# A change to a kernel

A Trainium2 kernel in Tile for eight cores. Each change is traced through the code before it is run; then its result is given, and at the end why.

## The inputs

From the reference program:

~~~python
D_MODEL = 1024
BATCH = 1
SEQ = 512
DEPTH = 1
HEAD_DIM = 64
N_ATT_HEADS = (D_MODEL // 2) // HEAD_DIM
N_RWKV_HEADS = (D_MODEL // 2) // HEAD_DIM
ATT_W = N_ATT_HEADS * HEAD_DIM
RWKV_W = N_RWKV_HEADS * HEAD_DIM
MIX_W = ATT_W + RWKV_W
GRID_W = 64
WIN_H = 8
WIN_W = 16
ROWS_PER_BLOCK = 2
D_DECAY_LORA = 64
D_AAA_LORA = 64
D_GATE_LORA = 128
N_DIR = 2
SHIFT_W = 3 * RWKV_W + N_DIR * D_DECAY_LORA + N_DIR * D_AAA_LORA + D_GATE_LORA
IN_PROJ_W = 3 * ATT_W + SHIFT_W
N_EXPERTS = 32
TOP_K = 4
D_EXPERT = D_MODEL
SWIGLU_ALPHA = 1.702
SWIGLU_LIMIT = 7.0
EXPERT_BLOCK = 128
RMS_EPS = 1e-5
GN_EPS = 64e-5
kernel_name = "hybrid_na2d_birwkv7_moe_block"
_drawn_inputs = setup_float32
def setup_float32(seed: int = 0) -> dict:
    key = jax.random.key(0)
    ks = jax.random.split(key, 32)
    L, D, C = DEPTH, D_MODEL, RWKV_W
    nrm = lambda k, s, sc: jax.random.normal(k, s, jnp.float32) * sc
    return {
        "x": nrm(ks[0], (BATCH, SEQ, D), 1.0),
        "norm1_w": 1.0 + nrm(ks[1], (L, D), 0.05),
        "w_in": nrm(ks[2], (L, D, IN_PROJ_W), D ** -0.5),
        "attn_rpb": nrm(ks[3], (L, N_ATT_HEADS, 2 * WIN_H - 1, 2 * WIN_W - 1), 0.1),
        "attn_norm_w": 1.0 + nrm(ks[4], (L, ATT_W), 0.05),
        "rwkv_mu_prev": jax.random.uniform(ks[5], (L, SHIFT_W), jnp.float32, 0.0, 0.5),
        "rwkv_mu_next": jax.random.uniform(ks[6], (L, SHIFT_W), jnp.float32, 0.0, 0.5),
        "rwkv_w0": nrm(ks[7], (L, N_DIR, C), 0.5),
        "rwkv_w2": nrm(ks[8], (L, N_DIR, D_DECAY_LORA, C), 0.1),
        "rwkv_a0": nrm(ks[9], (L, N_DIR, C), 0.5),
        "rwkv_a2": nrm(ks[10], (L, N_DIR, D_AAA_LORA, C), 0.1),
        "rwkv_g2": nrm(ks[11], (L, D_GATE_LORA, C), D_GATE_LORA ** -0.5),
        "rwkv_k_k": 0.85 + nrm(ks[12], (L, C), 0.05),
        "rwkv_k_a": 1.0 + nrm(ks[13], (L, C), 0.05),
        "rwkv_r_k": nrm(ks[14], (L, N_RWKV_HEADS, HEAD_DIM), 0.1),
        "rwkv_ln_w": 1.0 + nrm(ks[15], (L, C), 0.05),
        "rwkv_ln_b": nrm(ks[16], (L, C), 0.01),
        "w_o": nrm(ks[17], (L, MIX_W, D), MIX_W ** -0.5),
        "norm2_w": 1.0 + nrm(ks[18], (L, D), 0.05),
        "router_w": nrm(ks[19], (L, D, N_EXPERTS), D ** -0.5),
        "router_b": nrm(ks[20], (L, N_EXPERTS), 0.01),
        "expert_w_up": nrm(ks[21], (L, N_EXPERTS, D, 2 * D_EXPERT), D ** -0.5),
        "expert_b_up": nrm(ks[22], (L, N_EXPERTS, 2 * D_EXPERT), 0.01),
        "expert_w_down": nrm(ks[23], (L, N_EXPERTS, D_EXPERT, D), D_EXPERT ** -0.5),
        "expert_b_down": nrm(ks[24], (L, N_EXPERTS, D), 0.01),
        "final_norm_w": 1.0 + nrm(ks[25], (D,), 0.05),
    }
def setup_float32(seed=0):
    import zlib
    import numpy as np
    out = dict(_drawn_inputs(seed))
    spreads = {}
    factors = {'rwkv_ln_b': 7.773, 'expert_b_up': 8.0, 'expert_b_down': 8.0}
    for name, (base, spread) in spreads.items():
        noise = np.random.default_rng([zlib.crc32(name.encode()), seed]).standard_normal(out[name].shape)
        drawn = base * np.exp(spread * noise) if base else spread * noise
        out[name] = __import__('jax').numpy.asarray(drawn.astype(out[name].dtype))
    for name, factor in factors.items():
        out[name] = (out[name] * factor).astype(out[name].dtype)
    return out
def setup_inputs():
    return {k: jnp.asarray(v).astype(jnp.bfloat16) for k, v in setup_float32(0).items()}
~~~

## The kernel

This version passes the check below. Parts that the changes do not touch are left out, as marked.

~~~python
import math
import numpy as np
import concourse.bass as bass
from concourse import mybir
from concourse.kernels.custom_comms.mesh import tile_mesh_einops_device
BF = mybir.dt.bfloat16
F16 = mybir.dt.float16
F32 = mybir.dt.float32
I32 = mybir.dt.int32
U32 = mybir.dt.uint32
ALU = mybir.AluOpType
AF = mybir.ActivationFunctionType
AX = mybir.AxisListType
RG = [list(range(8))]
ALL = ("core_a", "core_b", "hbm")
NEG = -30000.0
SLOTS = 128
def input_shard_spec():
    return {
        "attn_rpb": (None, ALL, None, None),
        "rwkv_w0": (None, None, ALL),
        "rwkv_w2": (None, None, None, ALL),
# ... lines 23 to 40 left out
    il = ((f <= p) & same(64)).astype(np.float32)
    iu = ((f >= p) & same(64)).astype(np.float32)
# ... lines 43 to 45 left out
    ident = np.eye(128, dtype=np.float32)
    colw = np.zeros((128, 64), np.float32)
# ... lines 48 to 74 left out
def kernel(tc, ins, outs):
    nc = tc.nc
    V, S, T, G = nc.vector, nc.scalar, nc.tensor, nc.gpsimd
# ... lines 78 to 81 left out
    bpad = nc.dram_tensor("rpb_pad", [16, 128], BF)
    flip = [0]
    def evac(o, i, scale=None, eng=None):
        e = eng
        if e is None:
            flip[0] ^= 1
            e = "v" if flip[0] else "s"
        if e == "v":
            if scale is None:
                return V.tensor_copy(o, i)
            return V.tensor_scalar(out=o, in0=i, scalar1=float(scale), scalar2=None, op0=ALU.mult)
        if scale is None:
            return S.copy(o, i)
        return S.activation(o, i, AF.Copy, scale=float(scale))
    wpool = tc.alloc_tile_pool(name="wts", bufs=25)
    keep = tc.alloc_tile_pool(name="keep", bufs=1)
    psum = tc.alloc_tile_pool(name="psum", bufs=5, space=bass.MemoryType.PSUM)
    psat = tc.alloc_tile_pool(name="psat", bufs=1, space=bass.MemoryType.PSUM)
    def ps(dt=F32, tag="bank"):
        return (psum if tag == "bank" else psat).tile([128, 512 if dt == F32 else 1024], dt, name=tag, tag=tag)
    cst = keep.tile([128, carr.shape[1]], F16, name="cst")
    ident = cst[:, 0:128]
    cc = lambda k: cst[:, coff[k][0]:coff[k][0] + coff[k][1]]
    bc4 = lambda a: a.unsqueeze(1).to_broadcast([128, 4, 128])
    ph1 = tc.alloc_tile_pool(name="ph1", bufs=1)
    SD = nc.sync.dma_start
    SD(out=cst[:, 0:128], in_=cdram[:, 0:128])
    xts = [wpool.tile([128, 2, 1024], BF, name="wp", tag="w") for _ in range(2)]
    for i in range(4):
        SD(out=xts[i // 2][:, i % 2, :], in_=xin[i * 128:(i + 1) * 128, :])
    rows0 = ph1.tile([8, 128], BF, name="rows0")
    SD(out=rows0[:], in_=ins["norm1_w"][0].rearrange("(a b) -> a b", a=8))
    GD = nc.gpsimd.dma_start
    rows = ph1.tile([15, 128], BF, name="rows")
    V.memset(rows[:], 0.0)
    w0row = ph1.tile([1, 128], BF, name="w0row")
    for nm, r0 in (("rwkv_mu_prev", 0), ("rwkv_mu_next", 5)):
# ... lines 119 to 121 left out
    for nm, r in (("rwkv_k_k", 12), ("rwkv_k_a", 13), ("rwkv_r_k", 14)):
# ... lines 123 to 125 left out
    W = ins["w_in"][0]
    wlo = [wpool.tile([128, 4, 384], BF, name="wlo", tag="w") for _ in range(2)]
    for q in range(2):
        SD(out=wlo[q][:], in_=W[q * 512:(q + 1) * 512, 3072:3456].rearrange("(kt p) c -> p kt c", p=128))
    for nm, r0 in (("rwkv_mu_prev", 0), ("rwkv_mu_next", 5)):
# ... lines 131 to 134 left out
    wrk = wpool.tile([128, 8, 128], BF, name="wrk", tag="w")
    wgrp = wpool.tile([128, 8, 4, 64], BF, name="wp", tag="w")
# ... lines 137 to 141 left out
    w2bd = ph1.tile([128, 128], BF, name="w2bd")
    a2bd = ph1.tile([128, 128], BF, name="a2bd")
# ... lines 144 to 149 left out
    g2 = ph1.tile([128, 64], BF, name="g2")
    SD(out=g2[:], in_=ins["rwkv_g2"][0])
    lnw = ph1.tile([128, 64], BF, name="lnw")
    lnb = ph1.tile([128, 64], BF, name="lnb")
# ... lines 154 to 156 left out
    for q in range(4):
        t = wpool.tile([128, 2, 1024], BF, name="wp", tag="w")
# ... lines 159 to 161 left out
    xm = keep.tile([128, 1024], BF, name="xm")
    SD(out=xm[64:128, :], in_=xin[bass.ds(pid_s * 64, 64), :])
    n2w = keep.tile([64, 1024], BF, name="n2w")
    SD(out=n2w[:], in_=ins["norm2_w"][:, :].to_broadcast([64, 1024]))
    rw = keep.tile([128, 8, 32], BF, name="rw")
    SD(out=rw[:], in_=ins["router_w"][0].rearrange("(kt p) e -> p kt e", p=128))
    rb = keep.tile([64, 32], BF, name="rb")
    SD(out=rb[:], in_=ins["router_b"][:, :].to_broadcast([64, 32]))
    bd = keep.tile([32, 1024], BF, name="bd")
    SD(out=bd[:], in_=ins["expert_b_down"][0])
    bu_r = keep.tile([64, 128], BF, name="bu_r")
    SD(out=bu_r[:], in_=ins["expert_b_up"][0].rearrange("e (t c) -> (e t) c", c=128))
    anr = keep.tile([8, 64], BF, name="anr")
    SD(out=anr[:], in_=ins["attn_norm_w"][0].rearrange("(r c) -> r c", r=8))
    idb = keep.tile([128, 128], BF, name="idb")
# ... lines 177 to 179 left out
    n1v = ph1.tile([128, 8], F32, name="n1v")
    V.tensor_copy(n1v[:], pv0[:, 0:8])
    rp = ph1.tile([16, 128], BF, name="rp")
    V.memset(rp[:], 0.0)
    g2b = ph1.tile([128, 16, 64], BF, name="g2b")
    V.memset(g2b[:], 0.0)
    def warm(n, lhs=None, w=128, rhs=None):
        t = ps(tag="tp")
        for _ in range(n):
            T.matmul(t[0:(lhs if lhs is not None else ident).shape[-1], 0:w], lhsT=ident if lhs is None else lhs,
                     rhs=ident if rhs is None else rhs, start=True, stop=True)
    warm(28)
    xnTs = [wpool.tile([128, 4, 512], F16, name="wp", tag="w") for _ in range(2)]
    ss = ph1.tile([128, 4], F32, name="ss")
    rs = ph1.tile([128, 4], F32, name="rs")
    half = keep.tile([128, 4], F32, name="half")
    V.memset(half[:], -0.5)
    xsl, ptl, pws = {}, {}, []
    def nA(i):
        junk = ph1.tile([128, 1024], BF, name="junk", tag="raw", bufs=4)
        S.activation(junk[:], xts[i // 2][:, i % 2, :], AF.Square, accum_out=ss[:, i:i + 1])
        V.tensor_scalar(out=rs[:, i:i + 1], in0=ss[:, i:i + 1], scalar1=1.0 / 1024, scalar2=1e-5, op0=ALU.mult, op1=ALU.add)
        pws.append(G.tensor_tensor(out=rs[:, i:i + 1], in0=rs[:, i:i + 1], in1=half[:, 0:1], op=ALU.pow))
    def nB(i):
        xsl[i] = ph1.tile([128, 1024], F16, name="xs", tag="raw", bufs=4)
        V.tensor_scalar(out=xsl[i][:], in0=xts[i // 2][:, i % 2, :], scalar1=rs[:, i:i + 1], scalar2=None, op0=ALU.mult)
        ptl[i] = ps(F16)
        for kt in range(8):
            T.transpose(ptl[i][:, kt * 128:(kt + 1) * 128], xsl[i][:, kt * 128:(kt + 1) * 128], ident)
    def nC(i):
        pt = ptl[i]
        tsl = slice(i * 128, (i + 1) * 128)
        V.tensor_tensor(out=xnTs[0][:, :, tsl], in0=pt[:, 0:512].rearrange("p (k t) -> p k t", k=4),
                        in1=n1v[:, 0:4].unsqueeze(2).to_broadcast([128, 4, 128]), op=ALU.mult)
        V.tensor_tensor(out=xnTs[1][:, 0, tsl], in0=pt[:, 512:640], in1=n1v[:, 4:5].to_broadcast([128, 128]), op=ALU.mult)
        for kt in range(5, 8):
            S.activation(xnTs[1][:, kt - 4, tsl], pt[:, kt * 128:(kt + 1) * 128], AF.Copy, scale=n1v[:, kt:kt + 1])
    with tc.manual_schedule(engines={mybir.EngineType.DVE, mybir.EngineType.Activation, mybir.EngineType.PE}):
        nA(0)
        nA(1)
# ... lines 220 to 229 left out
    pw = pws[-1]
    with tc.issue_after(pw.ins):
        G.dma_start(out=rp[0:15, 48:79], in_=ins["attn_rpb"][0, 0])
        G.dma_start(out=bpad[:, :], in_=rp[:])
        bt = bpad[:, :]
        def toep(row0, nrow):
            base = bt[row0:row0 + nrow, 0:64]
            return bass.AP(tensor=base.tensor, offset=base.offset, ap=[[1, 64], [128, nrow], [1, 64]])
        G.dma_start(out=g2b[0:64, 0:15, :], in_=toep(0, 15))
        G.dma_start(out=g2b[64:128, 1:16, :], in_=toep(0, 15))
    def padded(name):
        t = ph1.tile([128, 514], F16, name=name)
        V.memset(t[:, 0:1], 0.0)
        V.memset(t[:, 513:514], 0.0)
        return t
    def proj_half(pt, lhs, h):
        hs = slice(h * 256, h * 256 + 256)
        for kt in range(8):
            T.matmul(pt[:, hs], lhsT=lhs(kt), rhs=xnTs[kt // 4][:, kt % 4, hs], start=(kt == 0), stop=(kt == 7))
    def proj(lhs):
        pt = ps()
        for kt in range(8):
            T.matmul(pt[:], lhsT=lhs(kt), rhs=xnTs[kt // 4][:, kt % 4, :], start=(kt == 0), stop=(kt == 7))
        return pt
    def shift(t, g, rows_=slice(0, 128)):
        sp = ps()
        for j, o in enumerate((1, 0, 2)):
            T.matmul(sp[:], lhsT=diag[rows_, g, j, :], rhs=t[rows_, o:o + 512], start=(j == 0), stop=(j == 2))
        return sp
    E = ph1.tile
    l_dw = lambda kt: wlo[kt // 4][:, kt % 4, 0:128]
    l_da = lambda kt: wlo[kt // 4][:, kt % 4, 128:256]
    l_dg = lambda kt: wlo[kt // 4][:, kt % 4, 256:384]
    l_rk = lambda kt: wrk[:, kt, :]
    l_qv = lambda kt: wgrp[:, kt, 0:2, :].rearrange("p a c -> p (a c)")
    l_kv = lambda kt: wgrp[:, kt, 2:4, :].rearrange("p a c -> p (a c)")
    one_r = keep.tile([128, 128], BF, name="one_r")
    V.memset(one_r[:], 1.0)
# ... lines 268 to 270 left out
    diag = ph1.tile([128, 5, 3, 128], F16, name="diag")
    def mkdiag(g):
        for j, col in enumerate((c0[:, g:g + 1], vec(g), vec(5 + g))):
            V.tensor_scalar(out=diag[:, g, j, :], in0=cc("dup") if g == 0 else ident, scalar1=col, scalar2=None, op0=ALU.mult)
    with tc.manual_schedule(engines={mybir.EngineType.PE, mybir.EngineType.DVE, mybir.EngineType.Activation}):
        pv = ps(BF)
        T.transpose(pv[:, 0:15], rows[:], idb[0:15, 0:15])
        vecs = ph1.tile([128, 16], F32, name="vecs")
        V.tensor_copy(vecs[:, 0:15], pv[:, 0:15])
        vec = lambda r: vecs[:, r:r + 1]
        c0 = ph1.tile([128, 5], F32, name="c0")
        V.tensor_tensor(out=c0[:], in0=vecs[:, 0:5], in1=vecs[:, 5:10], op=ALU.add)
        V.tensor_scalar(out=c0[:], in0=c0[:], scalar1=-1.0, scalar2=1.0, op0=ALU.mult, op1=ALU.add)
        hvec = ph1.tile([128, 3], F32, name="hvec")
        V.tensor_scalar(out=hvec[:, 0:2], in0=vecs[:, 10:12], scalar1=0.5, scalar2=None, op0=ALU.mult)
        V.tensor_scalar(out=hvec[:, 2:3], in0=vec(13), scalar1=-1.0, scalar2=1.0, op0=ALU.mult, op1=ALU.add)
        KK, KA = 12, 13
        rk16 = ph1.tile([128, 1], F16, name="rk16")
        V.tensor_copy(rk16[:], vec(14))
        p_dw, p_rk = ps(), ps()
        proj_half(p_dw, l_dw, 0)
        proj_half(p_rk, l_rk, 0)
        proj_half(p_dw, l_dw, 1)
        t_dw = padded("pdw")
        V.tensor_copy(t_dw[:, 1:513], p_dw[:])
        mkdiag(2)
        proj_half(p_rk, l_rk, 1)
        prk_t = padded("prk_t")
        S.copy(prk_t[:, 1:513], p_rk[:])
        dwp = shift(t_dw, 2)
        mkdiag(0)
        tdw = E([128, 512], F16, name="tdw", tag="q1")
        S.activation(tdw[:], dwp[:], AF.Tanh)
        p_da = ps()
        proj_half(p_da, l_da, 0)
        wps = ps()
        for i in range(4):
            ts = slice(i * 128, (i + 1) * 128)
            T.matmul(wps[:, ts], lhsT=tdw[:, ts], rhs=w2bd[:], start=True, stop=False)
            T.matmul(wps[:, ts], lhsT=one_r[0:1, :], rhs=w0row[:], start=False, stop=True)
        tw = E([128, 4, 128], F16, name="tw")
        S.activation(tw[:].rearrange("p a c -> p (a c)"), wps[:], AF.Tanh, scale=0.5)
        kp = shift(prk_t, 0, slice(64, 128))
        lwt = E([128, 4, 128], F16, name="lwt")
        V.tensor_scalar(out=lwt[:], in0=tw[:], scalar1=al, scalar2=al, op0=ALU.mult, op1=ALU.add)
        kk0 = E([128, 512], F16, name="kk0", tag="q6")
        S.activation(kk0[:], kp[:], AF.Copy, scale=vec(KK))
        sq = E([64, 512], BF, name="sq")
        V.tensor_tensor(out=sq[:], in0=kk0[0:64, :], in1=kk0[0:64, :], op=ALU.mult)
        proj_half(p_da, l_da, 1)
        t_da = padded("pda")
        V.tensor_copy(t_da[:, 1:513], p_da[:])
        ssp = ps()
        for i in range(4):
            T.matmul(ssp[:, i:i + 1], lhsT=sq[:, i * 128:(i + 1) * 128], rhs=one_r[0:64, 0:1], start=True, stop=True)
        rnt = E([128, 4], F32, name="rnt")
        V.tensor_scalar(out=rnt[:], in0=ssp[:, 0:4], scalar1=1e-24, scalar2=None, op0=ALU.max)
        rpow = G.tensor_tensor(out=rnt[:], in0=rnt[:], in1=half[:], op=ALU.pow)
        cums, cprs = ps(), ps()
        for o, mk_ in ((cums, ("iu", "il")), (cprs, ("su", "sl"))):
            for z in range(2):
                zs = slice(z * 64, z * 64 + 64)
                for i in range(4):
                    T.matmul(o[zs, i * 128:(i + 1) * 128], lhsT=lwt[:, i, zs], rhs=cc(mk_[z]), start=True, stop=True)
        mkdiag(3)
        dap = shift(t_da, 3)
        e1 = E([128, 512], F32, name="e1", tag="e1")
        e2 = E([128, 512], F32, name="e2", tag="e2")
        e3 = E([128, 512], F32, name="e3")
        S.activation(e3[:], cums[:], AF.Exp, scale=-1.0)
        S.activation(e2[:], cprs[:], AF.Exp)
        da = E([128, 512], F16, name="da", tag="q2")
        V.tensor_copy(da[:], dap[:])
        araw = ps()
        T.matmul(araw[:], lhsT=a2bd[:], rhs=da[:], start=True, stop=True)
        dr = E([128, 4, 128], F32, name="dr", tag="raw", bufs=4)
        for i in range(4):
            V.tensor_scalar(out=dr[:, i, :], in0=ident, scalar1=rnt[:, i:i + 1], scalar2=None, op0=ALU.mult)
        ta = E([128, 512], F16, name="ta", tag="q3")
        S.activation(ta[:], araw[:], AF.Tanh, bias=hvec[:, 1:2], scale=0.5)
        kf = E([128, 512], F16, name="kf", tag="q5")
        S.copy(kf[:], kp[:])
        S.activation(e1[:], cums[:], AF.Exp)
        rnp = ps()
        T.matmul(rnp[:], lhsT=ones32[:], rhs=dr[:].rearrange("p a c -> p (a c)"), start=True, stop=True)
        aa = E([128, 512], F16, name="aa")
        V.tensor_scalar(out=aa[:], in0=ta[:], scalar1=0.5, scalar2=0.5, op0=ALU.mult, op1=ALU.add)
        kkn = E([128, 512], F16, name="kkn")
        V.tensor_tensor(out=kkn[:], in0=rnp[:], in1=kk0[:], op=ALU.mult)
        akk = E([128, 512], F16, name="akk")
        V.tensor_tensor(out=akk[:], in0=kkn[:], in1=aa[:], op=ALU.mult)
        At = E([128, 512], BF, name="At")
        Bt = E([128, 512], BF, name="Bt")
        Kt = E([128, 512], BF, name="Kt")
        Rt = E([128, 512], BF, name="Rt")
        V.tensor_tensor(out=Bt[:], in0=akk[:], in1=e3[:], op=ALU.mult)
        V.tensor_tensor(out=At[:], in0=kkn[:], in1=e2[:], op=ALU.mult)
        p_qv = proj(l_qv)
        p_kv = proj(l_kv)
        rpj = shift(prk_t, 0, slice(0, 64))
        rf = E([128, 512], F16, name="rf", tag="rf")
        S.copy(rf[:], rpj[:])
    with tc.issue_after(rpow.ins):
        biasm = ph1.tile([128, 16, 64], F16, name="biasm")
        colw = cc("colw").unsqueeze(1).to_broadcast([128, 16, 64])
        G.tensor_tensor(out=biasm[:], in0=g2b[:], in1=colw, op=ALU.mult)
        negm = ph1.tile([128, 64], F16, name="negm")
        G.tensor_scalar(out=negm[:], in0=cc("colw"), scalar1=-NEG, scalar2=NEG, op0=ALU.mult, op1=ALU.add)
        G.tensor_tensor(out=biasm[:], in0=biasm[:], in1=negm[:].unsqueeze(1).to_broadcast([128, 16, 64]), op=ALU.add)
    p_dg = proj(l_dg)
    t_dg = padded("pdg")
    S.copy(t_dg[:, 1:513], p_dg[:])
    mkdiag(4)
    mkdiag(1)
    dgp = shift(t_dg, 4)
    sg = E([128, 512], F16, name="sg")
    S.activation(sg[:], dgp[:], AF.Tanh, scale=0.5)
    G.tensor_scalar(out=sg[:], in0=sg[:], scalar1=0.5, scalar2=0.5, op0=ALU.mult, op1=ALU.add)
    pq = p_qv
    qT = E([128, 512], F16, name="qT")
    V.memset(qT[64:128, :], 0.0)
    S.activation(qT[0:64, :], pq[0:64, :], AF.Copy, scale=0.125)
    pvr = padded("pvr")
    V.memset(pvr[0:64, :], 0.0)
    V.tensor_copy(pvr[64:128, 1:513], pq[64:128, :])
    pk = p_kv
    kv = E([128, 512], F16, name="kv")
    S.copy(kv[:], pk[:])
    vps = ps()
    for i in range(4):
        for j, o in enumerate((1, 0, 2)):
            T.matmul(vps[:, i * 64:(i + 1) * 64], lhsT=pvr[:, i * 128 + o:i * 128 + o + 128],
                     rhs=diag[:, 1, j, 64:128], start=(j == 0), stop=(j == 2))
        T.matmul(vps[:, 256 + i * 64:256 + (i + 1) * 64], lhsT=kv[:, i * 128:(i + 1) * 128],
                 rhs=ident[:, 64:128], start=True, stop=True)
    vt = E([128, 8, 64], F16, name="vt")
    S.copy(vt[:], vps[:].rearrange("p (a c) -> p a c", c=64))
    vr = vt[:, 0:4, :]
    va = vt[:, 4:8, :]
    gps = ps()
    for i in range(4):
        T.matmul(gps[:, i * 64:(i + 1) * 64], lhsT=sg[:, i * 128:(i + 1) * 128], rhs=g2[:], start=True, stop=True)
    gt = E([128, 4, 64], F16, name="gt")
    evac(gt[:], gps[:, 0:256].rearrange("p (a c) -> p a c", c=64), eng="s")
    t1 = E([128, 512], F16, name="t1", tag="q1")
    V.tensor_scalar(out=t1[:], in0=aa[:], scalar1=vec(KA), scalar2=hvec[:, 2:3], op0=ALU.mult, op1=ALU.add)
    kd = E([128, 512], F16, name="kd", tag="q2")
    V.tensor_tensor(out=kd[:], in0=kf[:], in1=t1[:], op=ALU.mult)
    V.tensor_tensor(out=Kt[:], in0=kd[:], in1=e3[:], op=ALU.mult)
    V.tensor_tensor(out=Rt[:], in0=rf[:], in1=e1[:], op=ALU.mult)
    prk = E([128, 512], F16, name="prk", tag="q3")
    G.tensor_tensor(out=prk[:], in0=rf[:], in1=kd[:], op=ALU.mult)
    cps = ps()
    for i in range(4):
        T.matmul(cps[:, i:i + 1], lhsT=prk[:, i * 128:(i + 1) * 128], rhs=rk16[:], start=True, stop=True)
    coef = E([128, 4], F32, name="coef")
    V.tensor_copy(coef[:], cps[:, 0:4])
    D = E([128, 8], F32, name="D")
    V.tensor_copy(D[0:64, :], e1[0:64, :].rearrange("p (c t) -> p c t", t=64)[:, :, 63])
    V.tensor_copy(D[64:128, :], e1[64:128, :].rearrange("p (c t) -> p c t", t=64)[:, :, 0])
    Db = D[:].unsqueeze(2).to_broadcast([128, 8, 64])
    Bh = E([128, 512], F16, name="Bh", tag="q4")
    Kh = E([128, 512], F16, name="Kh", tag="q5")
    v8 = lambda t: t[:].rearrange("p (c t) -> p c t", t=64)
    G.tensor_tensor(out=v8(Bh), in0=v8(Bt), in1=Db, op=ALU.mult)
    G.tensor_tensor(out=v8(Kh), in0=v8(Kt), in1=Db, op=ALU.mult)
    idd = E([128, 64], F16, name="idd")
    V.tensor_copy(idd[0:64, :], ident[0:64, 0:64])
    V.tensor_copy(idd[64:128, :], ident[64:128, 64:128])
    dD = E([128, 8, 64], F32, name="dD", tag="e2")
    G.tensor_tensor(out=dD[:], in0=idd[:].unsqueeze(1).to_broadcast([128, 8, 64]), in1=Db, op=ALU.mult)
    A16 = E([128, 512], F16, name="A16", tag="q6")
    G.tensor_tensor(out=A16[:], in0=kkn[:], in1=e2[:], op=ALU.mult)
    pb = ps(F16)
    pa = ps(F16)
    for i in range(4):
        ts = slice(i * 128, (i + 1) * 128)
        T.transpose(pb[:, ts], Bh[:, ts], ident)
        T.transpose(pb[:, 512 + i * 128:512 + (i + 1) * 128], Kh[:, ts], ident)
        T.transpose(pa[:, ts], A16[:, ts], ident)
    BKt = E([128, 2, 4, 128], F16, name="BKt")
    evac(BKt[:].rearrange("p a b c -> p (a b c)"), pb[:], eng="s")
    RHS = [E([128, 4, 128], F16, name=f"RHS{z}") for z in range(2)]
    pav = pa[:, 0:512].rearrange("p (a c) -> p a c", a=4)
    for z in range(2):
        evac(RHS[z][:, :, 0:64], pav[:, :, z * 64:z * 64 + 64])
    def gram(l, r, z):
        zs = slice(z * 64, z * 64 + 64)
        pt = ps()
        for i in range(4):
            ts = slice(i * 128, (i + 1) * 128)
            T.matmul(pt[:, ts], lhsT=l[zs, ts], rhs=r[zs, ts], start=True, stop=True)
        return pt
    def mk(name, z):
        tag = {"U": "L", "nW": "N", "Vc": "P"}.get(name) or (name[0] if name[0] in "NLYP" and name[1].isdigit() else None)
        if tag:
            return E([128, 512], F16, name=f"{name}{z}", tag=f"{tag}{z}", bufs=1 if tag == "P" else 2)
        return E([128, 512], F16, name=f"{name}{z}")
    def masked(o, p_, m):
        V.tensor_tensor(out=o[:].rearrange("p (a c) -> p a c", a=4), in0=p_[:].rearrange("p (a c) -> p a c", a=4),
                        in1=bc4(cc(m)), op=ALU.mult)
    def raw_copy(p_):
        raw = E([128, 512], F32, name="raw", tag="raw", bufs=4)
        S.copy(raw[:], p_[:])
        return raw
    def pmask(o, p_, m, raw=None):
        raw = raw or raw_copy(p_)
        G.tensor_tensor(out=o[:].rearrange("p (a c) -> p a c", a=4), in0=raw[:].rearrange("p (a c) -> p a c", a=4),
                        in1=bc4(cc(m)), op=ALU.mult)
    st = [{}, {}]
    for z in range(2):
        s = st[z]
        lo, up = ("sl", "su") if z == 0 else ("su", "sl")
        n_p = gram(Bt, At, z)
        l_p = gram(At, Bt, z)
        s["N16"], s["L16"], s["Nc"], s["Lb"] = [mk(n, z) for n in ("N16", "L16", "Nc", "Lb")]
        masked(s["N16"], n_p, up + "16")
        masked(s["L16"], l_p, lo + "16")
        pmask(s["Lb"], l_p, lo + "b")
        s["n_p"] = raw_copy(n_p)
    def mm4(lhs, rhs, w=128):
        pt = ps()
        for i in range(4):
            ws = slice(i * w, (i + 1) * w)
            T.matmul(pt[:, ws], lhsT=lhs[:, i * 128:(i + 1) * 128], rhs=rhs if rhs.shape[-1] == 16 else rhs[:, ws],
                     start=True, stop=True)
        return pt
    def step(fn):
        for z in range(2):
            fn(z, st[z], "s" if z == 0 else "v")
    def sq_step(z, s, a, b, na, nb):
        pn = mm4(s[b], s[a])
        s[na] = mk(na, z)
        evac(s[na][:], pn[:], eng="s")
        if nb:
            pl = mm4(s[a], s[b])
            s[nb] = mk(nb, z)
            evac(s[nb][:], pl[:], eng="v" if z == 0 else "s")
    def xc_step(z, s, n, a, o):
        pt = mm4(s[n], cc("nscol") if a is None else s[a], w=16)
        s[o] = E([128, 64], F16, name=f"{o}{z}")
        if a is None:
            V.tensor_tensor(out=s[o][:].rearrange("p (a c) -> p a c", a=4), in0=pt[:, 0:64].rearrange("p (a c) -> p a c", a=4),
                            in1=cc("scol").unsqueeze(1).to_broadcast([128, 4, 16]), op=ALU.add)
        else:
            V.tensor_tensor(out=s[o][:], in0=pt[:, 0:64], in1=s[a][:], op=ALU.add)
    def mstep(z, s, e, lhs, rhs, o, scale=None):
        pt = mm4(s[lhs], s[rhs])
        s[o] = mk(o, z)
        evac(s[o][:], pt[:], scale=scale, eng="s")
    step(lambda z, s, e: sq_step(z, s, "N16", "L16", "N2", "L2"))
    step(lambda z, s, e: xc_step(z, s, "N16", None, "X2c"))
    step(lambda z, s, e: sq_step(z, s, "N2", "L2", "N4", "L4"))
    step(lambda z, s, e: xc_step(z, s, "N2", "X2c", "X4c"))
    step(lambda z, s, e: sq_step(z, s, "N4", "L4", "N8", None))
    step(lambda z, s, e: xc_step(z, s, "N4", "X4c", "X8c"))
    step(lambda z, s, e: xc_step(z, s, "N8", "X8c", "X16c"))
    def expand(z, s, e):
        s["X16"] = mk("X16", z)
        V.tensor_tensor(out=s["X16"][:].rearrange("p (a k c) -> p a k c", a=4, k=8),
                        in0=s["X16c"][:].rearrange("p (a c) -> p a c", a=4).unsqueeze(2).to_broadcast([128, 4, 8, 16]),
                        in1=cc("m16").rearrange("p (k c) -> p k c", k=8).unsqueeze(1).to_broadcast([128, 4, 8, 16]),
                        op=ALU.mult)
        pt = ps(F16)
        for i in range(4):
            ts = slice(i * 128, (i + 1) * 128)
            T.transpose(pt[:, ts], s["X16"][:, ts], ident)
        s["Y16"] = mk("Y16", z)
        evac(s["Y16"][:], pt[:, 0:512], eng="s")
    step(expand)
    for z in range(2):
        pmask(st[z]["Nc"], None, "suc" if z == 0 else "slc", raw=st[z]["n_p"])
    for z in range(2):
        s = st[z]
        for nm, l in (("QB", Bt), ("QK", Kt)):
            s[nm] = mk(nm, z)
            pmask(s[nm], gram(l, Rt, z), "iu" if z == 0 else "il")
    for z in range(2):
        s = st[z]
        m_p = gram(Kt, At, z)
        s["MT"] = mk("MT", z)
        masked(s["MT"], m_p, "su" if z == 0 else "sl")
        mv = ps()
        for i in range(4):
            T.matmul(mv[:, i * 64:(i + 1) * 64], lhsT=s["MT"][:, i * 128:(i + 1) * 128], rhs=vr[:, i, :], start=True, stop=True)
        evac(RHS[z][:, :, 64:128], mv[:, 0:256].rearrange("p (a c) -> p a c", a=4), eng="s")
        s["RHS"] = RHS[z][:].rearrange("p a c -> p (a c)")
    step(lambda z, s, e: mstep(z, s, e, "Lb", "Y16", "P2"))
    def y32(z, s, e):
        pt = mm4(s["X16"], s["P2"])
        s["Y32"] = mk("Y32", z)
        V.tensor_tensor(out=s["Y32"][:], in0=s["Y16"][:], in1=pt[:], op=ALU.subtract)
    step(y32)
    step(lambda z, s, e: mstep(z, s, e, "Y32", "RHS", "U"))
    step(lambda z, s, e: mstep(z, s, e, "Nc", "U", "Vc"))
    def fin(z, s, e):
        pt = mm4(s["Y32"], s["Vc"])
        s["nW"] = mk("nW", z)
        V.tensor_tensor(out=s["nW"][:], in0=pt[:], in1=s["U"][:], op=ALU.subtract)
        s["nWv"] = s["nW"][:].rearrange("p (a c) -> p a c", a=4)
    step(fin)
    Gt = E([128, 8, 64], F16, name="Gt")
    Hs = E([128, 8, 64], F32, name="Hs", tag="e1")
    for c in range(2):
        cs_ = slice(c * 64, c * 64 + 64)
        gp = ps()
        for z in range(2):
            s = st[z]
            zs = slice(z * 64, z * 64 + 64)
            for i in range(4):
                bt_ = BKt[cs_, 0, i, zs]
                kt_ = BKt[cs_, 1, i, zs]
                T.matmul(gp[zs, i * 64:(i + 1) * 64], lhsT=s["nWv"][cs_, i, 0:64], rhs=bt_, start=True, stop=True)
                o = gp[zs, 256 + i * 64:256 + (i + 1) * 64]
                T.matmul(o, lhsT=kt_, rhs=vr[cs_, i, :], start=True, stop=False)
                T.matmul(o, lhsT=bt_, rhs=s["nWv"][cs_, i, 64:128], start=False, stop=True)
        gv = gp[:].rearrange("p (h a c) -> p h a c", h=2, a=4)
        V.tensor_tensor(out=Gt[:, c::2, :], in0=gv[:, 0], in1=dD[:, c::2, :], op=ALU.add)
        evac(Hs[:, c::2, :], gv[:, 1], eng="s")
    rp_ps = ps()
    for z in range(2):
        s = st[z]
        zs = slice(z * 64, z * 64 + 64)
        for i in range(4):
            ts = slice(i * 128, (i + 1) * 128)
            T.matmul(rp_ps[zs, ts], lhsT=s["nWv"][:, i, 0:64], rhs=s["QB"][:, ts], start=True, stop=True)
    Rp = E([128, 512], F16, name="Rp", tag="rf")
    V.tensor_tensor(out=Rp[:], in0=rp_ps[:], in1=Rt[:], op=ALU.add)
    Zs = E([128, 8, 64], F16, name="Zs")
    V.memset(Zs[0:64, 0, :], 0.0)
    V.memset(Zs[64:128, 7, :], 0.0)
    for n in range(7):
        for z in range(2):
            zs = slice(z * 64, z * 64 + 64)
            a, b = (n, n + 1) if z == 0 else (7 - n, 6 - n)
            if n == 0:
                V.tensor_copy(Zs[zs, b, :], Hs[zs, a, :])
                continue
            zp = ps()
            T.matmul(zp[zs, 0:64], lhsT=Gt[zs, a, :], rhs=Zs[zs, a, :], start=True, stop=True)
            V.tensor_tensor(out=Zs[zs, b, :], in0=zp[zs, 0:64], in1=Hs[zs, a, :], op=ALU.add)
    yp = ps()
    for i in range(4):
        ts = slice(i * 128, (i + 1) * 128)
        yo = slice(i * 64, (i + 1) * 64)
        for z in range(2):
            s = st[z]
            if z == 0:
                T.matmul(yp[:, yo], lhsT=s["QK"][:, ts], rhs=vr[:, i, :], start=True, stop=False)
            T.matmul(yp[:, yo], lhsT=s["QB"][:, ts], rhs=s["nWv"][:, i, 64:128], start=False, stop=False)
        for c in range(2):
            ch = 2 * i + c
            T.matmul(yp[c * 64:c * 64 + 64, yo], lhsT=Rp[:, ch * 64:(ch + 1) * 64], rhs=Zs[:, ch, :], start=False,
                     stop=False, skip_group_check=True)
        T.matmul(yp[:, yo], lhsT=st[1]["QK"][:, ts], rhs=vr[:, i, :], start=False, stop=True)
    warm(8, Zs[:, 7, :], 512, vt[:].rearrange("p a c -> p (a c)"))
    bst = E([128, 4, 6], F32, name="bst")
    mvv = E([128, 4, 2], F32, name="mvv")
    for i in range(4):
        V.bn_stats(out=bst[:, i, :], in_=yp[:, i * 64:(i + 1) * 64])
        V.bn_aggr(out=mvv[:, i, :], in_=bst[:, i, :])
    grs = E([128, 4], F32, name="grs")
    V.tensor_scalar(out=grs[:], in0=mvv[:, :, 1], scalar1=64e-5, scalar2=None, op0=ALU.add)
    G.tensor_tensor(out=grs[:], in0=grs[:], in1=half[:], op=ALU.pow)
    b4 = lambda a: a.unsqueeze(1).to_broadcast([128, 4, 64])
    gw = E([128, 4, 64], F16, name="gw")
    bon = E([128, 4, 64], F32, name="bon")
    bong = E([128, 4, 64], F16, name="bong")
    G.tensor_tensor(out=bon[:], in0=vr, in1=coef[:].unsqueeze(2).to_broadcast([128, 4, 64]), op=ALU.mult)
    G.tensor_tensor(out=bon[:], in0=bon[:], in1=b4(lnb[:]), op=ALU.add)
    G.tensor_tensor(out=bong[:], in0=bon[:], in1=gt[:], op=ALU.mult)
    G.tensor_tensor(out=gw[:], in0=gt[:], in1=b4(lnw[:]), op=ALU.mult)
    yn = E([128, 4, 64], F16, name="yn")
    rk_o = E([128, 4, 64], F16, name="rk_o")
    for i in range(4):
        V.tensor_scalar(out=yn[:, i, :], in0=yp[:, i * 64:(i + 1) * 64], scalar1=mvv[:, i, 0:1], scalar2=grs[:, i:i + 1],
                        op0=ALU.subtract, op1=ALU.mult)
    V.tensor_tensor(out=yn[:], in0=yn[:], in1=gw[:], op=ALU.mult)
    V.tensor_tensor(out=rk_o[:], in0=yn[:], in1=bong[:], op=ALU.add)
    mixs = keep.tile([64, 2, 512], F16, name="mixs")
    aps = None
    ats = ps(tag="ats")
    for i in range(4):
        ts = slice(i * 128, (i + 1) * 128)
        sp = ps(tag="sc")
        T.matmul(sp[:], lhsT=qT[:, ts], rhs=kv[:], start=True, stop=False)
        T.matmul(sp[:], lhsT=cc("flipm"), rhs=biasm[:, 7 - 2 * i:15 - 2 * i, :], start=False, stop=True)
        nm = E([128, 1], F32, name="nm", bufs=2)
        V.reduce_max(out=nm[:], in_=sp[:], axis=AX.X, negate=True)
        pe = E([128, 512], F16, name="pe", bufs=2)
        l = E([128, 1], F32, name="l", bufs=2)
        S.activation(pe[:], sp[:], AF.Exp, bias=nm[:], accum_out=l[:])
        rl = E([128, 1], F32, name="rl", bufs=2)
        V.reciprocal(rl[:], l[:])
        V.tensor_scalar(out=pe[:], in0=pe[:], scalar1=rl[:], scalar2=None, op0=ALU.mult)
        tp = ps(F16, tag="tp")
        for k in range(4):
            T.transpose(tp[:, k * 128:(k + 1) * 128], pe[:, k * 128:(k + 1) * 128], ident)
        pT = E([128, 512], F16, name="pT", bufs=2)
        evac(pT[:], tp[:, 0:512], eng="s")
        for k in range(4):
            T.matmul(ats[0:64, ts], lhsT=va[:, k, :], rhs=pT[:, k * 128:(k + 1) * 128], start=(k == 0), stop=(k == 3))
    evac(mixs[:, 0, :], ats[0:64, :], eng="s")
    rkp = ps(F16)
    for i in range(4):
        T.transpose(rkp[0:64, i * 128:(i + 1) * 128], rk_o[:, i, :], ident)
    evac(mixs[:, 1, :], rkp[0:64, 0:512], eng="v")
    warm(9, rk_o[:, 3, :], 512, vt[:].rearrange("p a c -> p (a c)"))
    mix = keep.tile([128, 8, 64], F16, name="mix")
    tile_mesh_einops_device(tc, mix[0:64], mixs[:, 0, :], rearrange="R p (S f) -> S p R f", replica_groups=RG, stream="a")
    tile_mesh_einops_device(tc, mix[64:128], mixs[:, 1, :], rearrange="R p (S f) -> S p R f", replica_groups=RG, stream="b")
    ph1.release()
    psat.release()
    wpool2 = tc.alloc_tile_pool(name="wts2", bufs=6)
    wu_d, wd_d = ins["expert_w_up"][0], ins["expert_w_down"][0]
    wt = {}
    hist = []
    def load_w(key, src):
        n = len(wt)
        pool = wpool2 if 21 <= n < 27 else wpool
        t = pool.tile([128, 8, 256], BF, name="wp", tag="w")
        d = nc.sync.dma_start(out=t[:], in_=src)
        if len(hist) >= 2:
            tc.add_manual_dep(d.ins, hist[-2].ins.name,
                              mybir.DependencyInfo(mybir.DependencyClass.Sync, mybir.DependencyReason.DATA), reason="throttle")
        hist.append(d)
        wt[key] = t
# ... lines 698 to 707 left out
    ph2 = tc.alloc_tile_pool(name="ph2", bufs=1)
    P2 = ph2.tile
    fnw = P2([64, 1024], BF, name="fnw")
    G.dma_start(out=fnw[:], in_=ins["final_norm_w"][:].unsqueeze(0).to_broadcast([64, 1024]))
    pv2 = ps(BF)
    T.transpose(pv2[0:64, 0:8], anr[:], idb[0:8, 0:8])
# ... lines 714 to 719 left out
    V.tensor_scalar(out=bu[:, :, 8:16], in0=bu[:, :, 8:16], scalar1=1.0, scalar2=None, op0=ALU.add)
# ... lines 721 to 728 left out
    V.tensor_scalar(out=ra[:], in0=ap_[0:64, 0:1], scalar1=1.0 / 512, scalar2=1e-5, op0=ALU.mult, op1=ALU.add)
    G.tensor_tensor(out=ra[:], in0=ra[:], in1=half[0:64, 0:1], op=ALU.pow)
    mxa = P2([64, 8, 64], F16, name="mxa")
    V.tensor_tensor(out=mxa[:], in0=mix[0:64], in1=anw[:].unsqueeze(2).to_broadcast([64, 8, 64]), op=ALU.mult)
    hx = P2([64, 1024], F32, name="hx")
    hw = P2([64, 1024], F16, name="hw")
    jk = P2([64, 1024], BF, name="jk")
    s2 = P2([64, 2], F32, name="s2")
    for hf in range(2):
        hs = slice(hf * 512, (hf + 1) * 512)
        pA = ps()
        pR = ps()
# ... lines 741 to 744 left out
        V.tensor_scalar(out=hx[:, hs], in0=pA[0:64, :], scalar1=ra[:], scalar2=None, op0=ALU.mult)
        V.tensor_tensor(out=hx[:, hs], in0=pR[0:64, :], in1=hx[:, hs], op=ALU.add)
        S.activation(jk[:, hs], hx[:, hs], AF.Square, accum_out=s2[:, hf:hf + 1])
        V.tensor_tensor(out=hw[:, hs], in0=hx[:, hs], in1=n2w[:, hs], op=ALU.mult)
    r2 = P2([64, 1], F32, name="r2")
    def rstd(o, a):
        V.tensor_tensor(out=o, in0=a[:, 0:1], in1=a[:, 1:2], op=ALU.add)
        V.tensor_scalar(out=o, in0=o, scalar1=1.0 / 1024, scalar2=1e-5, op0=ALU.mult, op1=ALU.add)
        G.tensor_tensor(out=o, in0=o, in1=half[0:64, 0:1], op=ALU.pow)
    rstd(r2[:], s2[:])
    hn = P2([64, 1024], F16, name="hn")
    V.tensor_scalar(out=hn[:], in0=hw[:], scalar1=r2[:], scalar2=None, op0=ALU.mult)
# ... lines 757 to 767 left out
    V.scalar_tensor_tensor(out=lg[:], in0=lp[0:64, 0:32], scalar=r2[:], in1=rb[:], op0=ALU.mult, op1=ALU.add)
    t8 = P2([64, 8], F32, name="t8")
    V.max(out=t8[:], in_=lg[:])
    nm4 = P2([64, 1], F32, name="nm4")
    V.tensor_scalar(out=nm4[:], in0=t8[:, 0:1], scalar1=-1.0, scalar2=None, op0=ALU.mult)
# ... lines 773 to 781 left out
    V.match_replace(out=rem[:], in_to_replace=t4[:], in_values=lg[:], imm_value=-3.0e38)
    V.reciprocal(gs[:], gs[:])
    gates = P2([64, 32], F32, name="gates")
    V.scalar_tensor_tensor(out=gates[:], in0=rem[:], scalar=-2.9e38, in1=ex[:], op0=ALU.is_lt, op1=ALU.mult)
# ... lines 786 to 801 left out
        V.tensor_tensor(out=hx[:, hs], in0=pb_[0:64, :], in1=hx[:, hs], op=ALU.add)
# ... lines 803 to 805 left out
    V.tensor_scalar(out=msk, in0=gr[:], scalar1=0.0, scalar2=None, op0=ALU.is_gt)
# ... lines 807 to 812 left out
    T.matmul(ppv, lhsT=tri[:], rhs=msk, start=True, stop=False)
    for d in range(1, 4):
        T.matmul(ppv, lhsT=allone[:], rhs=mskp[:, 3 - d:7 - d, :], start=False, stop=(d == 3))
    posm = P2([128, 4, 4], F32, name="posm")
    V.scalar_tensor_tensor(out=posm[:], in0=ppv, scalar=1.0, in1=msk, op0=ALU.add, op1=ALU.mult)
    V.tensor_scalar(out=posm[:], in0=posm[:], scalar1=-1.0, scalar2=None, op0=ALU.add)
    gr16 = P2([128, 4, 4], F16, name="gr16")
    V.tensor_copy(gr16[:], gr[:])
    NS = SLOTS
# ... lines 822 to 831 left out
        V.tensor_scalar(out=gsl[:], in0=gp_[:, 0:1], scalar1=0.5, scalar2=None, op0=ALU.mult)
# ... lines 833 to 894 left out
        V.tensor_tensor(out=hx[:, hs], in0=fp[0:64, :], in1=hx[:, hs], op=ALU.add)
        S.activation(jk[:, hs], hx[:, hs], AF.Square, accum_out=s2[:, hf:hf + 1])
        V.tensor_tensor(out=hx[:, hs], in0=hx[:, hs], in1=fnw[:, hs], op=ALU.mult)
    rstd(r2[:], s2[:])
    on = P2([64, 1024], BF, name="on")
# ... lines 900 to 903 left out
        V.tensor_scalar(out=on[:, hs], in0=hx[:, hs], scalar1=r2[:], scalar2=None, op0=ALU.mult)
# ... lines 905 to 912 left out
~~~

## The check

Each version is built for the chip and then run in the instruction-level simulator with its race detector on. The run must end, and the outputs must be finite and agree with the reference within bounds. A version can fail by a data race, a semaphore race, a deadlock, NaN or inf, wrong values, a read of memory that it has not written, or a refusal by the build. The simulator fills memory that was never written with NaN and refuses most reads of bytes that still belong to an earlier tile. Tile gives a tile its slot at its first write; tiles of one tag take their slots in the order in which the code first writes them, while other ready work may be reordered; a deadlock over slots is found when the kernel is built.

## Change 1, to the kernel above

~~~diff
--- before.py
+++ after.py
@@ -364,96 +364,7 @@
         Kt = E([128, 512], BF, name="Kt")
         Rt = E([128, 512], BF, name="Rt")
         V.tensor_tensor(out=Bt[:], in0=akk[:], in1=e3[:], op=ALU.mult)
-        V.tensor_tensor(out=At[:], in0=kkn[:], in1=e2[:], op=ALU.mult)
-        p_qv = proj(l_qv)
-        p_kv = proj(l_kv)
-        rpj = shift(prk_t, 0, slice(0, 64))
-        rf = E([128, 512], F16, name="rf", tag="rf")
-        S.copy(rf[:], rpj[:])
-    with tc.issue_after(rpow.ins):
-        biasm = ph1.tile([128, 16, 64], F16, name="biasm")
-        colw = cc("colw").unsqueeze(1).to_broadcast([128, 16, 64])
-        G.tensor_tensor(out=biasm[:], in0=g2b[:], in1=colw, op=ALU.mult)
-        negm = ph1.tile([128, 64], F16, name="negm")
-        G.tensor_scalar(out=negm[:], in0=cc("colw"), scalar1=-NEG, scalar2=NEG, op0=ALU.mult, op1=ALU.add)
-        G.tensor_tensor(out=biasm[:], in0=biasm[:], in1=negm[:].unsqueeze(1).to_broadcast([128, 16, 64]), op=ALU.add)
-    p_dg = proj(l_dg)
-    t_dg = padded("pdg")
-    S.copy(t_dg[:, 1:513], p_dg[:])
-    mkdiag(4)
-    mkdiag(1)
-    dgp = shift(t_dg, 4)
-    sg = E([128, 512], F16, name="sg")
-    S.activation(sg[:], dgp[:], AF.Tanh, scale=0.5)
-    G.tensor_scalar(out=sg[:], in0=sg[:], scalar1=0.5, scalar2=0.5, op0=ALU.mult, op1=ALU.add)
-    pq = p_qv
-    qT = E([128, 512], F16, name="qT")
-    V.memset(qT[64:128, :], 0.0)
-    S.activation(qT[0:64, :], pq[0:64, :], AF.Copy, scale=0.125)
-    pvr = padded("pvr")
-    V.memset(pvr[0:64, :], 0.0)
-    V.tensor_copy(pvr[64:128, 1:513], pq[64:128, :])
-    pk = p_kv
-    kv = E([128, 512], F16, name="kv")
-    S.copy(kv[:], pk[:])
-    vps = ps()
-    for i in range(4):
-        for j, o in enumerate((1, 0, 2)):
-            T.matmul(vps[:, i * 64:(i + 1) * 64], lhsT=pvr[:, i * 128 + o:i * 128 + o + 128],
-                     rhs=diag[:, 1, j, 64:128], start=(j == 0), stop=(j == 2))
-        T.matmul(vps[:, 256 + i * 64:256 + (i + 1) * 64], lhsT=kv[:, i * 128:(i + 1) * 128],
-                 rhs=ident[:, 64:128], start=True, stop=True)
-    vt = E([128, 8, 64], F16, name="vt")
-    S.copy(vt[:], vps[:].rearrange("p (a c) -> p a c", c=64))
-    vr = vt[:, 0:4, :]
-    va = vt[:, 4:8, :]
-    gps = ps()
-    for i in range(4):
-        T.matmul(gps[:, i * 64:(i + 1) * 64], lhsT=sg[:, i * 128:(i + 1) * 128], rhs=g2[:], start=True, stop=True)
-    gt = E([128, 4, 64], F16, name="gt")
-    evac(gt[:], gps[:, 0:256].rearrange("p (a c) -> p a c", c=64), eng="s")
-    t1 = E([128, 512], F16, name="t1", tag="q1")
-    V.tensor_scalar(out=t1[:], in0=aa[:], scalar1=vec(KA), scalar2=hvec[:, 2:3], op0=ALU.mult, op1=ALU.add)
-    kd = E([128, 512], F16, name="kd", tag="q2")
-    V.tensor_tensor(out=kd[:], in0=kf[:], in1=t1[:], op=ALU.mult)
-    V.tensor_tensor(out=Kt[:], in0=kd[:], in1=e3[:], op=ALU.mult)
-    V.tensor_tensor(out=Rt[:], in0=rf[:], in1=e1[:], op=ALU.mult)
-    prk = E([128, 512], F16, name="prk", tag="q3")
-    G.tensor_tensor(out=prk[:], in0=rf[:], in1=kd[:], op=ALU.mult)
-    cps = ps()
-    for i in range(4):
-        T.matmul(cps[:, i:i + 1], lhsT=prk[:, i * 128:(i + 1) * 128], rhs=rk16[:], start=True, stop=True)
-    coef = E([128, 4], F32, name="coef")
-    V.tensor_copy(coef[:], cps[:, 0:4])
-    D = E([128, 8], F32, name="D")
-    V.tensor_copy(D[0:64, :], e1[0:64, :].rearrange("p (c t) -> p c t", t=64)[:, :, 63])
-    V.tensor_copy(D[64:128, :], e1[64:128, :].rearrange("p (c t) -> p c t", t=64)[:, :, 0])
-    Db = D[:].unsqueeze(2).to_broadcast([128, 8, 64])
-    Bh = E([128, 512], F16, name="Bh", tag="q4")
-    Kh = E([128, 512], F16, name="Kh", tag="q5")
-    v8 = lambda t: t[:].rearrange("p (c t) -> p c t", t=64)
-    G.tensor_tensor(out=v8(Bh), in0=v8(Bt), in1=Db, op=ALU.mult)
-    G.tensor_tensor(out=v8(Kh), in0=v8(Kt), in1=Db, op=ALU.mult)
-    idd = E([128, 64], F16, name="idd")
-    V.tensor_copy(idd[0:64, :], ident[0:64, 0:64])
-    V.tensor_copy(idd[64:128, :], ident[64:128, 64:128])
-    dD = E([128, 8, 64], F32, name="dD", tag="e2")
-    G.tensor_tensor(out=dD[:], in0=idd[:].unsqueeze(1).to_broadcast([128, 8, 64]), in1=Db, op=ALU.mult)
-    A16 = E([128, 512], F16, name="A16", tag="q6")
-    G.tensor_tensor(out=A16[:], in0=kkn[:], in1=e2[:], op=ALU.mult)
-    pb = ps(F16)
-    pa = ps(F16)
-    for i in range(4):
-        ts = slice(i * 128, (i + 1) * 128)
-        T.transpose(pb[:, ts], Bh[:, ts], ident)
-        T.transpose(pb[:, 512 + i * 128:512 + (i + 1) * 128], Kh[:, ts], ident)
-        T.transpose(pa[:, ts], A16[:, ts], ident)
-    BKt = E([128, 2, 4, 128], F16, name="BKt")
-    evac(BKt[:].rearrange("p a b c -> p (a b c)"), pb[:], eng="s")
-    RHS = [E([128, 4, 128], F16, name=f"RHS{z}") for z in range(2)]
-    pav = pa[:, 0:512].rearrange("p (a c) -> p a c", a=4)
-    for z in range(2):
-        evac(RHS[z][:, :, 0:64], pav[:, :, z * 64:z * 64 + 64])
+        at_i = V.tensor_tensor(out=At[:], in0=kkn[:], in1=e2[:], op=ALU.mult)
     def gram(l, r, z):
         zs = slice(z * 64, z * 64 + 64)
         pt = ps()
@@ -518,13 +429,86 @@
         pt = mm4(s[lhs], s[rhs])
         s[o] = mk(o, z)
         evac(s[o][:], pt[:], scale=scale, eng="s")
+    with tc.issue_after(at_i.ins):
+        biasm = ph1.tile([128, 16, 64], F16, name="biasm")
+        colw = cc("colw").unsqueeze(1).to_broadcast([128, 16, 64])
+        V.tensor_tensor(out=biasm[:], in0=g2b[:], in1=colw, op=ALU.mult)
+        negm = ph1.tile([128, 64], F16, name="negm")
+        V.tensor_scalar(out=negm[:], in0=cc("colw"), scalar1=-NEG, scalar2=NEG, op0=ALU.mult, op1=ALU.add)
+        V.tensor_tensor(out=biasm[:], in0=biasm[:], in1=negm[:].unsqueeze(1).to_broadcast([128, 16, 64]), op=ALU.add)
+    A16 = E([128, 512], F16, name="A16", tag="q6")
+    G.tensor_tensor(out=A16[:], in0=kkn[:], in1=e2[:], op=ALU.mult)
+    p_qv = proj(l_qv)
     step(lambda z, s, e: sq_step(z, s, "N16", "L16", "N2", "L2"))
     step(lambda z, s, e: xc_step(z, s, "N16", None, "X2c"))
+    pq = p_qv
+    qT = E([128, 512], F16, name="qT")
+    V.memset(qT[64:128, :], 0.0)
+    S.activation(qT[0:64, :], pq[0:64, :], AF.Copy, scale=0.125)
+    pvr = padded("pvr")
+    V.memset(pvr[0:64, :], 0.0)
+    V.tensor_copy(pvr[64:128, 1:513], pq[64:128, :])
+    p_kv = proj(l_kv)
+    pk = p_kv
+    kv = E([128, 512], F16, name="kv")
+    S.copy(kv[:], pk[:])
+    vps = ps()
+    for i in range(4):
+        for j, o in enumerate((1, 0, 2)):
+            T.matmul(vps[:, i * 64:(i + 1) * 64], lhsT=pvr[:, i * 128 + o:i * 128 + o + 128],
+                     rhs=diag[:, 1, j, 64:128], start=(j == 0), stop=(j == 2))
+        T.matmul(vps[:, 256 + i * 64:256 + (i + 1) * 64], lhsT=kv[:, i * 128:(i + 1) * 128],
+                 rhs=ident[:, 64:128], start=True, stop=True)
+    vt = E([128, 8, 64], F16, name="vt")
+    S.copy(vt[:], vps[:].rearrange("p (a c) -> p a c", c=64))
+    vr = vt[:, 0:4, :]
+    va = vt[:, 4:8, :]
     step(lambda z, s, e: sq_step(z, s, "N2", "L2", "N4", "L4"))
     step(lambda z, s, e: xc_step(z, s, "N2", "X2c", "X4c"))
+    rpj = shift(prk_t, 0, slice(0, 64))
+    rf = E([128, 512], F16, name="rf", tag="rf")
+    S.copy(rf[:], rpj[:])
+    t1 = E([128, 512], F16, name="t1", tag="q1")
+    V.tensor_scalar(out=t1[:], in0=aa[:], scalar1=vec(KA), scalar2=hvec[:, 2:3], op0=ALU.mult, op1=ALU.add)
+    kd = E([128, 512], F16, name="kd", tag="q2")
+    V.tensor_tensor(out=kd[:], in0=kf[:], in1=t1[:], op=ALU.mult)
+    V.tensor_tensor(out=Kt[:], in0=kd[:], in1=e3[:], op=ALU.mult)
+    V.tensor_tensor(out=Rt[:], in0=rf[:], in1=e1[:], op=ALU.mult)
+    prk = E([128, 512], F16, name="prk", tag="q3")
+    G.tensor_tensor(out=prk[:], in0=rf[:], in1=kd[:], op=ALU.mult)
+    cps = ps()
+    for i in range(4):
+        T.matmul(cps[:, i:i + 1], lhsT=prk[:, i * 128:(i + 1) * 128], rhs=rk16[:], start=True, stop=True)
+    coef = E([128, 4], F32, name="coef")
+    V.tensor_copy(coef[:], cps[:, 0:4])
     step(lambda z, s, e: sq_step(z, s, "N4", "L4", "N8", None))
     step(lambda z, s, e: xc_step(z, s, "N4", "X4c", "X8c"))
     step(lambda z, s, e: xc_step(z, s, "N8", "X8c", "X16c"))
+    for z in range(2):
+        pmask(st[z]["Nc"], None, "suc" if z == 0 else "slc", raw=st[z]["n_p"])
+    D = E([128, 8], F32, name="D")
+    V.tensor_copy(D[0:64, :], e1[0:64, :].rearrange("p (c t) -> p c t", t=64)[:, :, 63])
+    V.tensor_copy(D[64:128, :], e1[64:128, :].rearrange("p (c t) -> p c t", t=64)[:, :, 0])
+    Db = D[:].unsqueeze(2).to_broadcast([128, 8, 64])
+    Bh = E([128, 512], F16, name="Bh", tag="q4")
+    Kh = E([128, 512], F16, name="Kh", tag="q5")
+    v8 = lambda t: t[:].rearrange("p (c t) -> p c t", t=64)
+    G.tensor_tensor(out=v8(Bh), in0=v8(Bt), in1=Db, op=ALU.mult)
+    G.tensor_tensor(out=v8(Kh), in0=v8(Kt), in1=Db, op=ALU.mult)
+    idd = E([128, 64], F16, name="idd")
+    V.tensor_copy(idd[0:64, :], ident[0:64, 0:64])
+    V.tensor_copy(idd[64:128, :], ident[64:128, 64:128])
+    dD = E([128, 8, 64], F32, name="dD", tag="e2")
+    G.tensor_tensor(out=dD[:], in0=idd[:].unsqueeze(1).to_broadcast([128, 8, 64]), in1=Db, op=ALU.mult)
+    p_dg = proj(l_dg)
+    t_dg = padded("pdg")
+    S.copy(t_dg[:, 1:513], p_dg[:])
+    mkdiag(4)
+    mkdiag(1)
+    dgp = shift(t_dg, 4)
+    sg = E([128, 512], F16, name="sg")
+    S.activation(sg[:], dgp[:], AF.Tanh, scale=0.5)
+    G.tensor_scalar(out=sg[:], in0=sg[:], scalar1=0.5, scalar2=0.5, op0=ALU.mult, op1=ALU.add)
     def expand(z, s, e):
         s["X16"] = mk("X16", z)
         V.tensor_tensor(out=s["X16"][:].rearrange("p (a k c) -> p a k c", a=4, k=8),
@@ -538,13 +522,24 @@
         s["Y16"] = mk("Y16", z)
         evac(s["Y16"][:], pt[:, 0:512], eng="s")
     step(expand)
+    gps = ps()
+    for i in range(4):
+        T.matmul(gps[:, i * 64:(i + 1) * 64], lhsT=sg[:, i * 128:(i + 1) * 128], rhs=g2[:], start=True, stop=True)
+    gt = E([128, 4, 64], F16, name="gt")
+    evac(gt[:], gps[:, 0:256].rearrange("p (a c) -> p a c", c=64), eng="s")
+    pb = ps(F16)
+    pa = ps(F16)
+    for i in range(4):
+        ts = slice(i * 128, (i + 1) * 128)
+        T.transpose(pb[:, ts], Bh[:, ts], ident)
+        T.transpose(pb[:, 512 + i * 128:512 + (i + 1) * 128], Kh[:, ts], ident)
+        T.transpose(pa[:, ts], A16[:, ts], ident)
+    BKt = E([128, 2, 4, 128], F16, name="BKt")
+    evac(BKt[:].rearrange("p a b c -> p (a b c)"), pb[:], eng="s")
+    RHS = [E([128, 4, 128], F16, name=f"RHS{z}") for z in range(2)]
+    pav = pa[:, 0:512].rearrange("p (a c) -> p a c", a=4)
     for z in range(2):
-        pmask(st[z]["Nc"], None, "suc" if z == 0 else "slc", raw=st[z]["n_p"])
-    for z in range(2):
-        s = st[z]
-        for nm, l in (("QB", Bt), ("QK", Kt)):
-            s[nm] = mk(nm, z)
-            pmask(s[nm], gram(l, Rt, z), "iu" if z == 0 else "il")
+        evac(RHS[z][:, :, 0:64], pav[:, :, z * 64:z * 64 + 64])
     for z in range(2):
         s = st[z]
         m_p = gram(Kt, At, z)
@@ -556,6 +551,11 @@
         evac(RHS[z][:, :, 64:128], mv[:, 0:256].rearrange("p (a c) -> p a c", a=4), eng="s")
         s["RHS"] = RHS[z][:].rearrange("p a c -> p (a c)")
     step(lambda z, s, e: mstep(z, s, e, "Lb", "Y16", "P2"))
+    for z in range(2):
+        s = st[z]
+        for nm, l in (("QB", Bt), ("QK", Kt)):
+            s[nm] = mk(nm, z)
+            pmask(s[nm], gram(l, Rt, z), "iu" if z == 0 else "il")
     def y32(z, s, e):
         pt = mm4(s["X16"], s["P2"])
         s["Y32"] = mk("Y32", z)
~~~

### Trace

**Step 1. The diff, hunk by hunk.**
- Hunk 1 names the At multiply `at_i`, still the last DVE line of the manual block. It removes from that place the q/k/v projections, `rpj`/`rf`, the `biasm`/`negm` work on G, the `p_dg` chain with `mkdiag(4)` and `mkdiag(1)`, `qT`, `pvr`, `kv`, `vps`, `vt`, `gps`, `gt`, `t1`…`Rt`, `prk`, `coef`, `D`, `Bh`, `Kh`, `dD`, `A16`, `pb`/`pa`, `BKt` and `RHS`.
- Hunk 2 puts most of these between the inverse steps. `biasm` moves to V under `issue_after(at_i.ins)`. The order is now `A16`, `p_qv`, sq/xc, `qT`/`pvr`/`p_kv`/`kv`/`vps`/`vt`, sq/xc, `rf`…`coef`, sq/xc/xc, Nc, `D`…`dD`, then the `p_dg` chain with `mkdiag(4)`, `mkdiag(1)`. Tags touched: q1 to q6, e1, e2, rf, bank, raw.
- Hunk 3 puts `gps`/`gt`, `pb`/`pa`, `BKt`, `RHS` after `step(expand)` and takes out the Nc and QB/QK masks.
- Hunk 4 puts the QB/QK grams after the P2 step.

**Step 2. `biasm` on DVE.** `V.tensor_tensor(out=biasm[:], in0=g2b[:], in1=colw, op=ALU.mult)`: both inputs are SBUF tensors starting at partition 0, so they share a quadrant, and the two-input hang condition in the Trainium skill does not arise. BF and F16 inputs with an F16 output are elementwise in fp32 inside the engine. `negm` uses two immediates; -30000 fits F16. g2b has a full memset and then the two toep DMAs; Tile tracks these as producers. The DVE now waits for DMAs issued on G after `pw`. Those DMAs need `rp`, `bpad` and the memsets, none of which come after At. No cycle. The later reader is `biasm[:, 7 - 2 * i:15 - 2 * i, :]`, within 0..15 for i = 0..3 (7..14 down to 1..8).

**Step 3. Rotating tags with one slot.**
- q6: `kk0`, then `A16`. kk0's readers are `sq` and `kkn`, both earlier.
- e2: `e2`, then `dD`. Readers of e2 are At and A16; A16 is now written well before dD.
- q1: `tdw`/`t1`; tdw is read by wps earlier. q2: `da`/`kd`; da is read by araw. q3: `ta`/`prk`; ta is read by aa.
- q5: `kf`/`Kh`; kf is read by kd, which stands before Kh. kd is in the block after X4c and Kh in the one after X16c.
- e1: `e1`/`Hs`; Rt and the D copies precede Hs. rf: `rf`/`Rp`; Rt and prk precede Rp.

**Step 4. Tag raw, four slots.** First writes run dr, L raw z=0, N raw z=0, L raw z=1, N raw z=1, QB0, QK0, QB1, QK1. The N raws are read by the Nc masks. Do those still precede the QB raws? Yes: Nc now comes after X16c, QB after P2. dr is released by `rnp`, in the manual block. At most two N raws are held while L raws recycle. No slot cycle.

**Step 5. PSUM tag bank, five slots.** `p_qv` is held over sq_step N2/L2 and xc_step X2c. For z = 0 the sequence is pn, pl, then z = 1 pn, pl, then two xc banks. Each of these is emptied by its own evac, and none of those evacs needs p_qv's bank. So one bank is pinned and four rotate until `qT` and the `pvr` copy empty p_qv. p_kv is emptied by one `S.copy`. pb and pa together hold two, released by BKt and RHS. No bank waits for a later first write.

**Step 6. N/L slots.** N16, N2, N4, N8, nW in two slots per z: N4 needs N16 free; its last reader is the X2c xc_step, before it. The order of these steps is untouched.

**Step 7. Names and first reads in the moved blocks.** Kt is written after X4c and read by gram(Kt, At) and by Kh, both later. Rt is written there too; the QB grams come later. vr is defined with vt, before `mv`. RHS is defined before `evac(RHS[z][:, :, 64:128]…)`. sg is written before gps. idd precedes dD. These are in order. One further operand must be checked: the `vps` matmuls read
`rhs=diag[:, 1, j, 64:128]`.

Who writes `diag[:, 1]`? Only `mkdiag(1)`, through `out=diag[:, g, j, :]` with g = 1. In the version before, `mkdiag(4)` and `mkdiag(1)` stood ahead of `vps`. Now the trace has `vps` just before the N4/L4 step, and `mkdiag(1)` much later, after `dD` and after `S.copy(t_dg[:, 1:513], p_dg[:])`.

**Step 8. Does another line write it?** The calls are `mkdiag(2)`, `mkdiag(0)`, `mkdiag(3)` in the manual block, which is printed in full, and then `mkdiag(4)`, `mkdiag(1)` at the late place. The diag tile is created just above `def mkdiag`, and no memset of it is printed between creation and vps; lines 268 to 270 come before its creation. So at vps the groups 2, 0 and 3 are written and groups 1 and 4 are not.

First trip i = 0, j = 0: `lhsT=pvr[:, 1:129]`, `rhs=diag[:, 1, 0, 64:128]`: 128 partitions × 64 F16 columns with no writer. A middle trip i = 2, j = 1 reads `diag[:, 1, 1, 64:128]`, also unwritten; the last, i = 3, j = 2, reads `diag[:, 1, 2, 64:128]`, the same.

**Step 9. Could scheduling rescue it?** Could mkdiag(1) be hoisted, since its inputs `c0` and `vecs` are long ready? Dependencies are taken from traced access order. With the matmul traced first and the write second, the pair is a write-after-read, so mkdiag(1) must wait for vps. Hoisting is forbidden, and the read comes first on every schedule. `diag` has its own tag in ph1, so nothing before wrote those bytes under it, and an earlier tile's ownership is not the matter. They hold the fill pattern.

**Step 10. What follows.** The bytes are NaN fill. If the read itself were let through, vps columns 0 to 255 would be NaN, then vt and vr, then `mv`, the state and the outputs. The primary event is the read of unwritten memory by the vps matmul.

**Step 11. The remaining places.** `mkdiag(4)` still precedes `shift(t_dg, 4)`. The QB/QK masks come before `rp_ps` and `yp`, their readers. `evac` without eng is called only for RHS here, so the flip only alternates V and S. Both can read PSUM and write F16 to SBUF.

**Step 12. Weighing.** Slots, banks, engines and the other first reads close. One fault is certain on every schedule: vps consumes `diag[:, 1]` before its only writer. The expected first failure is the read of never-written memory, with NaN as its consequence if it is reported only downstream.

Verdict before the run: it reads memory that it has not written, or goes out of bounds (chance of passing: 3 in 100).

### Result

The version read memory that it had not written, or went out of bounds.

~~~text
concourse.bass_interp.WorkerFailure: Worker process crashed during simulation: 1 (exit code 1), 2 (exit code 1), 3 (exit code 1), 4 (exit code 1), 5 (exit code 1), 6 (exit code 1), 7 (exit code 1), 8 (exit code 1)
Worker 1 raised RuntimeError: Attempt to read data for sbuf tensor diag_324 (id: 51) accessed memory that's uninitialized
(The other workers' errors are in this exception's `raised`, and on stderr.)
~~~

## Trying a fix

Steps 7 to 9 found this. The tensor in the message, `diag_324`, is the `diag` tile, whose group 1 the `vps` matmuls read before `mkdiag(1)`. Workers 1 to 8 crashed; worker 1's error is printed. The repair needs `mkdiag(1)` traced ahead of `vps`; `mkdiag(4)` already precedes its reader.

~~~diff
--- before.py
+++ after.py
@@ -453,4 +453,5 @@
     kv = E([128, 512], F16, name="kv")
     S.copy(kv[:], pk[:])
+    mkdiag(1)
     vps = ps()
     for i in range(4):
@@ -505,5 +506,4 @@
     S.copy(t_dg[:, 1:513], p_dg[:])
     mkdiag(4)
-    mkdiag(1)
     dgp = shift(t_dg, 4)
     sg = E([128, 512], F16, name="sg")
~~~

The three writes of `diag[:, 1]` now precede all twelve `vps` matmuls that read it, so Tile orders them as producers. Their inputs `c0`, `vecs` and `ident` are written before. No tile, slot or bank is added. What remains is a second fault hidden behind the first: another first read. The walk through the printed tags and moved operands found none, but the left-out lines keep some doubt. Chance of passing: 88 in 100.

The patched version passed the check.

The pass confirms that the call's place was the fault: moving `mkdiag(1)` alone, with its three writes ahead of the twelve `vps` matmuls, is enough, and no second fault lay behind it. It is a cure that adds no other order and keeps the rest of the change. It gives up only the late place of that call. No second printed place needs it. The patched version was not run on a chip.

## Why change 1 failed

The deciding rule comes from Tile and from the check: Tile orders conflicting accesses as traced, and a tile's bytes need a writer before a matmul such as `vps` reads them. Before the change, `mkdiag(1)` stood ahead of `vps`, which protected the read. A chip would be harmed too: the code shows `vps`, and through `vt` the value path, built from leftover SBUF bytes. What those bytes would hold on a chip was not observed.

The trace in hindsight. The trace's verdict was right. Step 7 decided it by asking who writes `diag[:, 1]`; step 8 listed the groups written by then, and step 9 closed the rescue by scheduling. Step 4's list of first writes under tag raw is incomplete: the printed `junk` and `xs` tiles share that tag and are written before `dr`; the change does not move them, so the step's conclusion stands. The patched version, which keeps the other moves, settles the doubts closed in steps 2 to 6 and 11 as far as the simulator goes: the `biasm` work on the DVE, the tag order, the bank count and `mkdiag(4)` before `shift(t_dg, 4)`. The trace named no second fault, and the run of the patched version showed none.

To carry over. When a change moves a consumer such as `vps`, or a writer of what it reads such as `mkdiag(1)`, in the traced order (here both moved down, the writer past its consumer), list each operand slice the consumer reads, down to the group index, and find that slice's writer above the new place; a tile written in other groups does not cover it.
